# A change to a kernel

A Trainium2 kernel in Tile. Each change is traced through the code before it is run; then its result is given, and at the end why.

## The inputs

From the reference program:

~~~python
D_MODEL = 1024
BATCH = 1
SEQ = 512
DEPTH = 1
HEAD_DIM = 64
NA_HEADS = 8
NB_HEADS = 8
NB_KV_HEADS = 2
GRID_W = 64
NA_KH_MAX = 8
NA_KW = 16
WIN = 128
BLOCK = 128
ROPE_THETA = 10000.0
D_FF = 2816
EPS = 1e-6
WIDTH_A = NA_HEADS * HEAD_DIM
WIDTH_BQ = NB_HEADS * HEAD_DIM
WIDTH_BKV = NB_KV_HEADS * HEAD_DIM
D_IN = 3 * WIDTH_A + WIDTH_BQ + 2 * WIDTH_BKV + 2 * D_MODEL
SPLITS = (WIDTH_A, 2 * WIDTH_A, 3 * WIDTH_A,
          3 * WIDTH_A + WIDTH_BQ,
          3 * WIDTH_A + WIDTH_BQ + WIDTH_BKV,
          3 * WIDTH_A + WIDTH_BQ + 2 * WIDTH_BKV,
          3 * WIDTH_A + WIDTH_BQ + 2 * WIDTH_BKV + D_MODEL)
DEPTH_2 = 2
N_MIXERS = 2
CONV_K = 4
M_INNER = 2 * D_MODEL
M_HEADS = 4
M_DV = M_INNER // M_HEADS
M_DK = M_DV // 2
M_CHUNK = 64
R_WIDTH = 3 * D_MODEL // 2
R_BLOCKS = 8
R_BS = R_WIDTH // R_BLOCKS
LRU_C = 8.0
N_A = (DEPTH_2 + 1) // 2
N_B = DEPTH_2 // 2
_drawn_inputs = setup_inputs
def setup_inputs(seed=0):
    out = dict(first_inputs(seed))
    for name, value in second_inputs(seed + 1).items():
        if name != "x":
            out[name + "_2"] = value
    return out
def setup_inputs(seed=0):
    import zlib
    import numpy as np
    out = dict(_drawn_inputs(seed))
    spreads = {}
    factors = {'ffn1_norm': 3.975,
     'mix_norm': 8.0,
     'na_rpb': 5.038,
     'sink_logit': 8.0,
     'ffn2_norm': 4.755,
     'm_conv_b_2': 3.162,
     'm_b_i_2': 64.0,
     'm_skip_2': 3.59,
     'r_b_a_2': 55.734,
     'r_b_x_2': 29.102,
     'm_norm_w_2': 3.101}
    for name, (base, spread) in spreads.items():
        noise = np.random.default_rng([zlib.crc32(name.encode()), seed]).standard_normal(out[name].shape)
        drawn = base * np.exp(spread * noise) if base else spread * noise
        out[name] = __import__('jax').numpy.asarray(drawn.astype(out[name].dtype))
    for name, factor in factors.items():
        out[name] = (out[name] * factor).astype(out[name].dtype)
    return out
~~~

## The kernel

This version passes the check below.

~~~python
from contextlib import ExitStack
import concourse.bass as bass
import concourse.tile as tile
from concourse import mybir
from concourse.masks import make_identity
from concourse._compat import with_exitstack
F32 = mybir.dt.float32
F32R = mybir.dt.float32r
AF = mybir.ActivationFunctionType
ALU = mybir.AluOpType
PSUM = bass.MemoryType.PSUM
P = 128
T = 512
D = 1024
KD = D // P
FF = 2816
KF = FF // P
EPS = 1e-6
NEG = -1e30
BIG = 3e38
WU = 1024
VEC = {}
_n = 0
for _name, _w in (
    ("g1", 8), ("gm", 8), ("g2", 8), ("gf", 8), ("l0", 8), ("l1", 8), ("fin", 8),
    ("mcw", 64), ("mcb", 16), ("mnw", 16), ("msk", 16),
    ("rcw", 48), ("rcb", 12), ("rba", 12), ("rbx", 12), ("lam", 12),
    ("sink", 8), ("bi", 1), ("bf", 1),
):
    VEC[_name] = (_n, _w)
    _n += _w
NVEC = _n
@with_exitstack
def kernel_body(ctx: ExitStack, tc: tile.TileContext, a, out):
    nc = tc.nc
    V, S, G, PE = nc.vector, nc.scalar, nc.gpsimd, nc.tensor
    cp = ctx.enter_context(tc.tile_pool(name="cp", bufs=1))
    ap = ctx.enter_context(tc.tile_pool(name="ap", bufs=70))
    vp = ctx.enter_context(tc.tile_pool(name="vp", bufs=5))
    wp = ctx.enter_context(tc.tile_pool(name="wp", bufs=4))
    sp = ctx.enter_context(tc.tile_pool(name="sp", bufs=24))
    dp = ctx.enter_context(tc.tile_pool(name="dp", bufs=4))
    pp = ctx.enter_context(tc.tile_pool(name="pp", bufs=8, space=PSUM))
    def act_tile(dt=F32):
        return ap.tile([P, T], dt, tag="act", name="act")
    def bank():
        return pp.tile([P, T], F32, tag="bank", name="bank")
    def small(n):
        return sp.tile([P, 16], F32, tag="small", name="small")[:, :n]
    def f(t):
        return t.bitcast(F32)
    h = []
    for k in range(KD):
        t = act_tile()
        (S if k % 2 == 0 else G).dma_start(t, a["xT"][k * P : (k + 1) * P, :])
        h.append(t)
    vec = cp.tile([P, NVEC], F32, tag="vec", name="vec")
    G.dma_start(vec, a["vec"])
    def vc(name, i=0, n=None):
        o, w = VEC[name]
        return vec[:, o + i : o + i + (1 if n is None else n)]
    ident = cp.tile([P, P], F32, tag="ident", name="ident")
    make_identity(nc, ident)
    ones = cp.tile([P, T], F32, tag="ones", name="ones")
    V.memset(ones, 1.0)
    mhalf = cp.tile([P, 16], F32, tag="mhalf", name="mhalf")
    G.memset(mhalf, -0.5)
    def wload(src, cols=WU):
        raw = wp.tile([P, WU], F32, tag="raw", name="raw")
        nc.sync.dma_start(raw[:, :cols], src)
        hi = wp.tile([P, WU], F32R, tag="hi", name="hi")
        S.copy(hi[:, :cols], raw[:, :cols])
        lo = wp.tile([P, WU], F32R, tag="lo", name="lo")
        V.tensor_tensor(lo[:, :cols], raw[:, :cols], f(hi[:, :cols]), op=ALU.subtract)
        return hi, lo
    def mm3(ps, st, mv, start, stop):
        PE.matmul(ps, st[0], mv[0], start=start, stop=False)
        PE.matmul(ps, st[0], mv[1], start=False, stop=False)
        PE.matmul(ps, st[1], mv[0], start=False, stop=stop)
    def cut(pair, sl):
        return pair[0][:, sl], pair[1][:, sl]
    def split(x):
        hi = act_tile(F32R)
        S.copy(hi, x)
        lo = act_tile(F32R)
        V.tensor_tensor(lo, x, f(hi), op=ALU.subtract)
        return hi, lo
    def rowcol(t):
        return t.rearrange("p (r c) -> p r c", c=64)
    def colrow(t):
        return t.rearrange("p (c r) -> p r c", r=8)
    def operand(x, gain, perm=False):
        xs = []
        for k in range(KD):
            hi, lo = act_tile(F32R), act_tile(F32R)
            xi, hv, lv = (rowcol(x[k]), colrow(hi), colrow(lo)) if perm else (x[k], hi, lo)
            S.activation(hv, xi, AF.Copy, scale=gain[:, k : k + 1])
            V.scalar_tensor_tensor(lv, xi, gain[:, k : k + 1], f(hv), op0=ALU.mult, op1=ALU.subtract)
            xs.append((hi, lo))
        return xs
    def group(w, xs, ps=None, start=True, stop=True, base=0):
        if ps is None:
            ps = bank()
        n = len(xs)
        for k in range(n):
            c = (base + k) * P
            mm3(ps, cut(w, slice(c, c + P)), xs[k], start and k == 0, stop and k == n - 1)
        return ps
    def stats(x, perm=False):
        acc = None
        for k in range(KD):
            sq = act_tile()
            S.activation(sq, x[k], AF.Square)
            if k == KD - 1 and perm:
                t = act_tile()
                V.tensor_tensor(colrow(t), rowcol(sq), rowcol(acc), op=ALU.add)
                sq = t
            elif k:
                V.tensor_tensor(sq, sq, acc, op=ALU.add)
            acc = sq
        ps = bank()
        for b in range(4):
            PE.matmul(ps[:, b : b + 1], acc[:, b * P : (b + 1) * P], ones[:, :1], start=True, stop=True)
        ms = small(4)
        V.tensor_scalar(ms, ps[:, :4], 1.0 / D, EPS, op0=ALU.mult, op1=ALU.add)
        rs = small(4)
        G.tensor_tensor(rs, ms, mhalf[:, :4], op=ALU.pow)
        return rs, rows(rs)
    def rows(rs):
        ps = bank()
        for b in range(4):
            PE.matmul(ps[:, b * P : (b + 1) * P], rs[:, b : b + 1].to_broadcast([P, P]), ident, start=True, stop=True)
        rb = act_tile()
        V.tensor_copy(rb, ps)
        return rb
    def silu2(ps, rb):
        g = act_tile()
        V.tensor_tensor(g, ps, rb, op=ALU.mult)
        th = act_tile()
        S.activation(th, g, AF.Tanh, scale=0.5)
        s = act_tile()
        V.scalar_tensor_tensor(s, th, 1.0, g, op0=ALU.add, op1=ALU.mult)
        return s
    def ffn(x, gain, gu, dn):
        xs = operand(x, gain)
        _, rb = stats(x)
        pr = []
        for j in range(KF):
            pg = group(wload(gu[2 * j]), xs)
            pu = group(wload(gu[2 * j + 1]), xs)
            s = silu2(pg, rb)
            u = act_tile()
            V.tensor_tensor(u, pu, rb, op=ALU.mult)
            V.tensor_tensor(u, u, s, op=ALU.mult)
            pr.append(split(u))
        for o in range(KD):
            ps = bank()
            for k0 in range(0, KF, 8):
                k1 = min(KF, k0 + 8)
                w = wload(dn[o][:, k0 * P : k1 * P], (k1 - k0) * P)
                group(w, pr[k0:k1], ps, start=k0 == 0, stop=k1 == KF)
            V.scalar_tensor_tensor(x[o], ps, 0.25, x[o], op0=ALU.mult, op1=ALU.add)
    ffn(h, vc("g1", 0, 8), a["gu1"], a["dn1"])
    def mixer(x):
        xs = operand(x, vc("gm", 0, 8), perm=True)
        rs, rb = stats(x, perm=True)
        win = a["win"]
        qc, kc = [], []
        for i in range(4):
            ps = group(wload(win[i]), xs)
            t = act_tile()
            V.scalar_tensor_tensor(t, ps, 0.125, rb, op0=ALU.mult, op1=ALU.mult)
            qc.append(t)
        for i in range(4):
            ps = group(wload(win[4 + i]), xs)
            t = act_tile()
            V.tensor_tensor(t, ps, rb, op=ALU.mult)
            kc.append(t)
        vps = [bank() for _ in range(4)]
        for kk in range(4):
            w = wload(win[8 + kk])
            for b in range(4):
                for j in range(2):
                    k = 2 * kk + j
                    mm3(vps[b], cut(xs[k], slice(b * P, b * P + P)), cut(w, slice(j * T, (j + 1) * T)),
                        k == 0, k == KD - 1)
        va = []
        for b in range(4):
            t = act_tile()
            S.activation(t, vps[b], AF.Copy, scale=rs[:, b : b + 1])
            va.append(t)
        bias = []
        for i in range(6):
            t = act_tile()
            G.dma_start(t, a["bias"][i])
            bias.append(t)
        def softmax(ps, n, e, bt, nm, sm, i, init):
            sx = act_tile()
            V.tensor_tensor_reduce(sx[:, :n], ps, bt, scale=-1.0, scalar=init, op0=ALU.add, op1=ALU.min,
                                   accum_out=nm[:, i : i + 1])
            S.activation(e, sx[:, :n], AF.Exp, bias=nm[:, i : i + 1], scale=-1.0, accum_out=sm[:, i : i + 1])
        def diag(r):
            d = dp.tile([P, P], F32, tag="diag", name="diag")
            G.tensor_scalar(d, ident, r, None, op0=ALU.mult)
            return d
        ya = []
        for i in range(4):
            po = bank()
            for hf in range(2):
                for e in range(2):
                    ro = slice(64 * e, 64 * e + 64)
                    hd = slice((2 * i + e) * 64, (2 * i + e) * 64 + 64)
                    wid = (256, 256) if hf == 0 else (256, 128)
                    tot = sum(wid)
                    ps = bank()
                    for j in range(2):
                        b = 2 * hf + j
                        pj = ps[:, 256 * j : 256 * j + wid[j]]
                        if b < 3:
                            PE.matmul(pj, qc[i][ro, 64 + 128 * b : 192 + 128 * b], kc[i][ro, 128 * b : 128 * b + 256],
                                      start=True, stop=True)
                        else:
                            PE.matmul(pj[0:64], qc[i][ro, 0:64], kc[i][ro, 0:128], start=True, stop=True)
                            PE.matmul(pj[64:128], qc[i][ro, 448:512], kc[i][ro, 384:512], start=True, stop=True)
                    nm, sm, rc = small(2), small(2), small(2)
                    pm = act_tile()
                    for j in range(2):
                        if 2 * hf + j < 3:
                            bt = bias[i][:, e * 256 : e * 256 + 256]
                        else:
                            bt = bias[4 + i // 2][:, (2 * (i % 2) + e) * 128 : (2 * (i % 2) + e) * 128 + 128]
                        c = slice(256 * j, 256 * j + wid[j])
                        softmax(ps[:, c], wid[j], pm[:, c], bt, nm, sm, j, BIG)
                    V.reciprocal(rc, sm)
                    pt = bank()
                    dg = [diag(rc[:, j : j + 1]) for j in range(2)]
                    for c in range(0, tot, P):
                        PE.matmul(pt[:, c : c + P], pm[:, c : c + P], dg[c // 256], start=True, stop=True)
                    ptc = act_tile()
                    S.copy(ptc[:, :tot], pt[:, :tot])
                    for j in range(2):
                        b = 2 * hf + j
                        if b < 3:
                            for kb in range(2):
                                c = 256 * j + kb * P
                                PE.matmul(po[ro, 64 + 128 * b : 192 + 128 * b], va[b + kb][:, hd], ptc[:, c : c + P],
                                          start=kb == 0, stop=kb == 1)
                        else:
                            PE.matmul(po[ro, 0:64], va[0][:, hd], ptc[:, 256:320], start=True, stop=True)
                            PE.matmul(po[ro, 448:512], va[3][:, hd], ptc[:, 320:384], start=True, stop=True)
            ya.append(split(po))
        cos, sin = act_tile(), act_tile()
        G.dma_start(cos, a["rope"][0])
        G.dma_start(sin, a["rope"][1])
        def rope(ps, scale):
            t = act_tile()
            V.scalar_tensor_tensor(rowcol(t), colrow(ps), scale, colrow(rb), op0=ALU.mult, op1=ALU.mult)
            r = act_tile()
            for q in range(4):
                s = q ^ 1
                nc.sync.dma_start(r[32 * q : 32 * q + 32, :], t[32 * s : 32 * s + 32, :])
            V.tensor_tensor(r, r, sin, op=ALU.mult)
            V.tensor_tensor(t, t, cos, op=ALU.mult)
            V.tensor_tensor(t, t, r, op=ALU.add)
            return t
        kb_ = rope(group(wload(win[16]), xs), 1.0)
        qb = [rope(group(wload(win[12 + i]), xs), 0.125) for i in range(4)]
        ps = group(wload(win[17]), xs)
        t = act_tile()
        V.tensor_tensor(rowcol(t), colrow(ps), colrow(rb), op=ALU.mult)
        pv = bank()
        for b in range(4):
            PE.transpose(pv[:, b * P : (b + 1) * P], t[:, b * P : (b + 1) * P], ident)
        vb = act_tile()
        S.copy(vb, pv)
        def gate(i):
            ps = group(wload(win[i]), xs)
            g = act_tile()
            V.tensor_tensor(g, ps, rb, op=ALU.mult)
            S.activation(g, g, AF.Tanh, scale=0.5)
            return g
        ga = [gate(18 + o) for o in range(KD)]
        mask = act_tile()
        V.memset(mask[:, :384], 0.0)
        G.affine_select(mask[:, 0:128], mask[:, 0:128], pattern=[[1, 128]], compare_op=ALU.is_ge, fill=NEG,
                        base=0, channel_multiplier=-1)
        G.affine_select(mask[:, 256:384], mask[:, 256:384], pattern=[[-1, 128]], compare_op=ALU.is_ge, fill=NEG,
                        base=0, channel_multiplier=1)
        nsink = small(8)
        V.tensor_scalar(nsink, vc("sink", 0, 8), -1.0, None, op0=ALU.mult)
        yb = [(act_tile(F32R), act_tile(F32R)) for _ in range(4)]
        for nb in range(4):
            b0, b1 = max(0, nb - 1), min(4, nb + 2)
            n = (b1 - b0) * P
            mo = (b0 - nb + 1) * P
            po = bank()
            for g in range(2):
                ro = slice(64 * g, 64 * g + 64)
                nm, sm = small(4), small(4)
                es = []
                for i in range(4):
                    ps = bank()
                    PE.matmul(ps[:, :n], qb[i][ro, nb * P : nb * P + P], kb_[ro, b0 * P : b1 * P],
                              start=True, stop=True)
                    e = act_tile()
                    softmax(ps[:, :n], n, e[:, :n], mask[:, mo : mo + n], nm, sm, i,
                            nsink[:, 4 * g + i : 4 * g + i + 1])
                    es.append(e)
                rc = small(4)
                V.tensor_tensor(rc, nm, vc("sink", 4 * g, 4), op=ALU.add)
                S.activation(rc, rc, AF.Exp)
                V.tensor_tensor(rc, rc, sm, op=ALU.add)
                V.reciprocal(rc, rc)
                dg = [diag(rc[:, i : i + 1]) for i in range(4)]
                for kb in range(b0, b1):
                    pt = bank()
                    for i in range(4):
                        c = (kb - b0) * P
                        PE.matmul(pt[:, i * P : (i + 1) * P], es[i][:, c : c + P], dg[i], start=True, stop=True)
                    ptc = act_tile()
                    S.copy(ptc, pt)
                    PE.matmul(po[ro, :], vb[:, kb * P + 64 * g : kb * P + 64 * g + 64], ptc,
                              start=kb == b0, stop=kb == b1 - 1)
            for i in range(4):
                hv, lv = (colrow(z)[:, 2 * nb : 2 * nb + 2, :] for z in yb[i])
                pi = rowcol(po)[:, 2 * i : 2 * i + 2, :]
                S.copy(hv, pi)
                V.tensor_tensor(lv, pi, f(hv), op=ALU.subtract)
        gb = [gate(26 + o) for o in range(KD)]
        for br, gt, y in ((a["wba"], ga, ya), (a["wbb"], gb, yb)):
            for o2 in range(4):
                w = wload(br[o2])
                for j in range(2):
                    o = 2 * o2 + j
                    ps = group(w, y, base=4 * j)
                    V.scalar_tensor_tensor(gt[o], gt[o], 1.0, ps, op0=ALU.add, op1=ALU.mult)
        mg = []
        for o in range(KD):
            V.tensor_tensor(ga[o], ga[o], gb[o], op=ALU.add)
            mg.append(split(ga[o]))
        for o in range(KD):
            ps = group(wload(a["wout"][o]), mg)
            V.scalar_tensor_tensor(rowcol(x[o]), colrow(ps), 0.5, rowcol(x[o]), op0=ALU.mult, op1=ALU.add)
    mixer(h)
    ffn(h, vc("g2", 0, 8), a["gu2"], a["dn2"])
    def mlstm(x):
        g0 = small(8)
        V.tensor_tensor(g0, vc("gf", 0, 8), vc("l0", 0, 8), op=ALU.mult)
        xs = operand(x, g0)
        rs1, rb1 = stats(x)
        for k in range(KD):
            V.scalar_tensor_tensor(x[k], x[k], vc("gf", k), rb1, op0=ALU.mult, op1=ALU.mult)
        rs2, rb2 = stats(x)
        rs = small(4)
        V.tensor_tensor(rs, rs1, rs2, op=ALU.mult)
        rsh = small(4)
        V.tensor_scalar(rsh, rs, 0.5, None, op0=ALU.mult)
        rb = act_tile()
        V.tensor_tensor(rb, rb1, rb2, op=ALU.mult)
        nwh = small(16)
        V.tensor_scalar(nwh, vc("mnw", 0, 16), 0.5, None, op0=ALU.mult)
        skq = small(16)
        V.tensor_scalar(skq, vc("msk", 0, 16), 0.25, None, op0=ALU.mult)
        ps = group(wload(a["mif"]), xs)
        R = slice(0, 4)
        def row():
            return act_tile()[R, :]
        it, ft = row(), row()
        V.tensor_tensor(it, ps[0:4, :], rb[0:4, :], op=ALU.mult)
        V.tensor_scalar(it, it, vc("bi")[R], None, op0=ALU.add)
        V.tensor_tensor(ft, ps[32:36, :], rb[32:36, :], op=ALU.mult)
        V.tensor_scalar(ft, ft, vc("bf")[R], None, op0=ALU.add)
        t = row()
        V.scalar_tensor_tensor(t, ft, -1.0, ft, op0=ALU.mult, op1=ALU.max)
        S.activation(t, t, AF.Exp, scale=-1.0)
        l = log1p(t, row)
        V.scalar_tensor_tensor(ft, ft, 0.0, l, op0=ALU.min, op1=ALU.subtract)
        ct = row()
        V.tensor_tensor_scan(ct, ones[R, :], ft, 0.0, op0=ALU.mult, op1=ALU.add)
        gt = row()
        V.tensor_tensor(gt, it, ct, op=ALU.subtract)
        cm = row()
        V.tensor_tensor_scan(cm, ones[R, :], gt, 0.0, op0=ALU.mult, op1=ALU.max)
        mt = row()
        V.tensor_tensor(mt, ct, cm, op=ALU.add)
        ps = bank()
        for b in range(4):
            PE.transpose(ps[:, 4 * b : 4 * b + 4], gt[:, b * P : (b + 1) * P], ident[R, R])
            PE.transpose(ps[:, 16 + 4 * b : 20 + 4 * b], mt[:, b * P : (b + 1) * P], ident[R, R])
        gT = small(16)
        V.tensor_copy(gT, ps[:, 0:16])
        em = small(16)
        S.activation(em, ps[:, 16:32], AF.Exp, scale=-1.0)
        ys = []
        for hd in range(4):
            mh = a["mh"][hd]
            xm, xc2, xcs = [], [], []
            for j in range(4):
                ps = group(wload(mh[j]), xs)
                t = act_tile()
                V.tensor_tensor(t, ps, rb, op=ALU.mult)
                xm.append(split(t))
                c = conv(t, "mcw", 16, "mcb", 4 * hd + j)
                th = act_tile()
                S.activation(th, c, AF.Tanh, scale=0.5)
                V.scalar_tensor_tensor(c, th, 1.0, c, op0=ALU.add, op1=ALU.mult)
                xc2.append(c)
                xcs.append(split(c))
            vps = [bank() for _ in range(4)]
            for kk in range(2):
                w = wload(mh[14 + kk])
                for b in range(4):
                    for j in range(2):
                        k = 2 * kk + j
                        mm3(vps[b], cut(xm[k], slice(b * P, b * P + P)), cut(w, slice(j * T, (j + 1) * T)),
                            k == 0, k == 3)
            vt = []
            for b in range(4):
                t = vp.tile([P, T + 8], F32, tag="v", name="v")
                S.copy(t[:, :T], vps[b])
                G.memset(t[:, T : T + 1], 1.0)
                vt.append(t)
            qk = []
            for i in range(2):
                w = wload(mh[12 + i])
                w3 = tuple(z.rearrange("p (k m) -> p k m", k=4) for z in w)
                for m in range(2):
                    ps = bank()
                    for k in range(4):
                        mm3(ps, tuple(z[:, k, m * P : (m + 1) * P] for z in w3), xcs[k], k == 0, k == 3)
                    t = act_tile()
                    S.activation(t, ps, AF.Copy, scale=(1.0 / 32, 0.5)[i])
                    qk.append(t)
            z2 = []
            for j in range(4):
                z2.append(silu2(group(wload(mh[4 + j]), xs), rb))
            ops = [bank() for _ in range(4)]
            for kk in range(4):
                w = wload(mh[8 + kk])
                for b in range(4):
                    for j in range(2):
                        k = 2 * kk + j
                        mm3(ops[b], cut(xs[k], slice(b * P, b * P + P)), cut(w, slice(j * T, (j + 1) * T)),
                            k == 0, k == KD - 1)
            ot = []
            for b in range(4):
                t = act_tile()
                S.activation(t, ops[b], AF.Tanh, scale=rsh[:, b : b + 1])
                ot.append(t)
            ps = bank()
            PE.matmul(ps, ident[R, hd : hd + 1].to_broadcast([4, P]), cm, start=True, stop=True)
            cb = act_tile()
            V.tensor_copy(cb, ps)
            sm = []
            for s in range(4):
                n = T - s * P
                ps = bank()
                for k in range(2):
                    PE.matmul(ps[:, :n], qk[2 + k][:, s * P : s * P + P], qk[k][:, s * P :], start=k == 0, stop=k == 1)
                e = act_tile()
                V.tensor_scalar(e[:, :n], cb[:, s * P :], gT[:, 4 * s + hd : 4 * s + hd + 1], 0.0,
                                op0=ALU.subtract, op1=ALU.max)
                S.activation(e[:, :n], e[:, :n], AF.Exp, scale=-1.0)
                G.affine_select(e[:, :P], e[:, :P], pattern=[[1, P]], compare_op=ALU.is_ge, fill=0.0,
                                base=0, channel_multiplier=-1)
                V.tensor_tensor(e[:, :n], ps[:, :n], e[:, :n], op=ALU.mult)
                sm.append(e)
            s1, s2, dn, ss = small(4), small(4), small(4), small(4)
            qp = []
            for b in range(4):
                pa, pb = bank(), bank()
                for s in range(b + 1):
                    st = sm[s][:, (b - s) * P : (b - s) * P + P]
                    PE.matmul(pa[:, :256], st, vt[s][:, 0:256], start=s == 0, stop=s == b)
                    PE.matmul(pb[:, :257], st, vt[s][:, 256:513], start=s == 0, stop=s == b)
                V.tensor_copy(dn[:, b : b + 1], pb[:, 256:257])
                t = ot[b]
                V.scalar_tensor_tensor(t[:, :256], t[:, :256], 1.0, pa[:, :256], op0=ALU.add, op1=ALU.mult,
                                       accum_out=s1[:, b : b + 1])
                V.scalar_tensor_tensor(t[:, 256:], t[:, 256:], 1.0, pb[:, :256], op0=ALU.add, op1=ALU.mult,
                                       accum_out=s2[:, b : b + 1])
                qp.append(t)
            V.tensor_tensor(s1, s1, s2, op=ALU.add)
            V.tensor_scalar(s1, s1, -1.0 / T, None, op0=ALU.mult)
            for b in range(4):
                t = act_tile()
                S.activation(t, qp[b], AF.Square, bias=s1[:, b : b + 1], accum_out=ss[:, b : b + 1])
            w_ = small(4)
            V.scalar_tensor_tensor(dn, dn, -1.0, dn, op0=ALU.mult, op1=ALU.max)
            V.tensor_tensor(dn, dn, em.rearrange("p (b h) -> p h b", h=4)[:, hd, :], op=ALU.max)
            V.reciprocal(w_, dn)
            V.tensor_scalar(w_, w_, 0.5, None, op0=ALU.mult)
            V.tensor_tensor(ss, ss, w_, op=ALU.mult)
            V.tensor_tensor(ss, ss, w_, op=ALU.mult)
            V.tensor_scalar(ss, ss, 1.0 / T, EPS, op0=ALU.mult, op1=ALU.add)
            G.tensor_tensor(ss, ss, mhalf[:, :4], op=ALU.pow)
            V.tensor_tensor(w_, w_, ss, op=ALU.mult)
            for b in range(4):
                V.tensor_scalar(qp[b], qp[b], s1[:, b : b + 1], w_[:, b : b + 1], op0=ALU.add, op1=ALU.mult)
            for j in range(4):
                ps = bank()
                for b in range(4):
                    PE.transpose(ps[:, b * P : (b + 1) * P], qp[b][:, j * P : (j + 1) * P], ident)
                i = 4 * hd + j
                S.activation(xc2[j], xc2[j], AF.Copy, scale=skq[:, i : i + 1])
                V.scalar_tensor_tensor(xc2[j], ps, nwh[:, i : i + 1], xc2[j], op0=ALU.mult, op1=ALU.add)
                V.tensor_tensor(xc2[j], xc2[j], z2[j], op=ALU.mult)
                ys.append(split(xc2[j]))
            if hd % 2 == 1:
                for o in range(KD):
                    ps = group(wload(a["mo"][hd // 2][o]), ys)
                    V.tensor_tensor(x[o], ps, x[o], op=ALU.add)
                ys = []
    def log1p(y, mk):
        z = mk()
        V.tensor_scalar(z, y, 2.0, None, op0=ALU.add)
        V.reciprocal(z, z)
        V.tensor_tensor(z, z, y, op=ALU.mult)
        z2 = mk()
        V.tensor_tensor(z2, z, z, op=ALU.mult)
        p = mk()
        V.tensor_scalar(p, z2, 1.0 / 19, None, op0=ALU.mult)
        for d in range(17, 1, -2):
            V.scalar_tensor_tensor(p, p, 1.0 / d, z2, op0=ALU.add, op1=ALU.mult)
        V.scalar_tensor_tensor(p, p, 1.0, z, op0=ALU.add, op1=ALU.mult)
        V.tensor_scalar(p, p, 2.0, None, op0=ALU.mult)
        return p
    def conv(t, w, nt, b, i):
        c = act_tile()
        V.tensor_scalar(c, t, vc(w, 3 * nt + i), vc(b, i), op0=ALU.mult, op1=ALU.add)
        for j in range(2, -1, -1):
            s = 3 - j
            V.scalar_tensor_tensor(c[:, s:], t[:, : T - s], vc(w, j * nt + i), c[:, s:], op0=ALU.mult, op1=ALU.add)
        return c
    mlstm(h)
    def rglru(x):
        xs = operand(x, vc("l1", 0, 8))
        _, rb = stats(x)
        bah, bxh = small(12), small(12)
        V.tensor_scalar(bah, vc("rba", 0, 12), 0.5, None, op0=ALU.mult)
        V.tensor_scalar(bxh, vc("rbx", 0, 12), 0.5, None, op0=ALU.mult)
        lam = vc("lam", 0, 12)
        t = small(12)
        V.scalar_tensor_tensor(t, lam, -1.0, lam, op0=ALU.mult, op1=ALU.max)
        S.activation(t, t, AF.Exp, scale=-1.0)
        l = log1p(t, lambda: small(12))
        spl = small(12)
        V.tensor_scalar(spl, lam, -1.0, 0.0, op0=ALU.mult, op1=ALU.max)
        V.tensor_tensor(spl, spl, l, op=ALU.add)
        sp4, sp2 = small(12), small(12)
        V.tensor_scalar(sp4, spl, -4.0, None, op0=ALU.mult)
        V.tensor_scalar(sp2, spl, 2.0, None, op0=ALU.mult)
        blocks = ((0, 0), (1, 0), (0, 1), (1, 1), (2, 1), (1, 2), (2, 2))
        ys = []
        for p in range(4):
            xc, xcs = [], []
            for j in range(3):
                i = 3 * p + j
                ps = group(wload(a["rxr"][i]), xs)
                t = act_tile()
                V.tensor_tensor(t, ps, rb, op=ALU.mult)
                c = conv(t, "rcw", 12, "rcb", i)
                xc.append(c)
                xcs.append(split(c))
            z2 = [silu2(group(wload(a["rg"][3 * p + j]), xs), rb) for j in range(3)]
            gates = []
            for gi in range(2):
                w = wload(a["rgate"][p][gi], 7 * P)
                pss = []
                for m in range(3):
                    ps = bank()
                    bl = [n for n in range(7) if blocks[n][1] == m]
                    for n in bl:
                        mm3(ps, cut(w, slice(n * P, n * P + P)), xcs[blocks[n][0]], n == bl[0], n == bl[-1])
                    th = act_tile()
                    i = 3 * p + m
                    S.activation(th, ps, AF.Tanh, bias=(bah, bxh)[gi][:, i : i + 1], scale=0.5)
                    pss.append(th)
                gates.append(pss)
            tqs, avs = [], []
            for j in range(3):
                i = 3 * p + j
                av = act_tile()
                S.activation(av, gates[0][j], AF.Exp, bias=sp4[:, i : i + 1], scale=sp4[:, i : i + 1])
                tq = gates[0][j]
                S.activation(tq, gates[0][j], AF.Tanh, bias=sp2[:, i : i + 1], scale=sp2[:, i : i + 1])
                tqs.append(tq)
                avs.append(av)
            for j in range(3):
                S.activation(tqs[j], tqs[j], AF.Sqrt)
            for j in range(3):
                u = gates[1][j]
                V.scalar_tensor_tensor(u, u, 1.0, xc[j], op0=ALU.add, op1=ALU.mult)
                V.scalar_tensor_tensor(tqs[j], avs[j], 1.0, tqs[j], op0=ALU.add, op1=ALU.mult)
                V.tensor_tensor(u, u, tqs[j], op=ALU.mult)
                hs = tqs[j]
                V.tensor_tensor_scan(hs, avs[j], u, 0.0, op0=ALU.mult, op1=ALU.add)
                V.tensor_tensor(hs, hs, z2[j], op=ALU.mult)
                ys.append(split(hs))
            if p % 2 == 1:
                for o in range(KD):
                    ps = group(wload(a["ro"][p // 2][o], 6 * P), ys)
                    V.scalar_tensor_tensor(x[o], ps, 0.25, x[o], op0=ALU.mult, op1=ALU.add)
                ys = []
    rglru(h)
    _, rb = stats(h)
    for k in range(KD):
        t = act_tile()
        V.scalar_tensor_tensor(t, h[k], vc("fin", k), rb, op0=ALU.mult, op1=ALU.mult)
        (nc.sync if k % 2 == 0 else S).dma_start(out[k * P : (k + 1) * P, :], t)
def layouts(inputs):
    import numpy as np
    i = {k: np.asarray(v) for k, v in inputs.items()}
    def kt(w):
        k, m = w.shape
        return np.ascontiguousarray(w.reshape(k // P, P, m).transpose(1, 0, 2)).reshape(P, -1)
    def cols(w):
        return [kt(w[:, c : c + P]) for c in range(0, w.shape[1], P)]
    def kpairs(w):
        return [kt(w[k : k + 2 * P]) for k in range(0, w.shape[0], 2 * P)]
    a = {"xT": np.ascontiguousarray(i["x"][0].T)}
    for n in ("1", "2"):
        g, u = cols(i[f"ffn{n}_w_gate"][0]), cols(i[f"ffn{n}_w_up"][0])
        a["gu" + n] = np.stack([w for p in zip(g, u) for w in p])
        a["dn" + n] = np.stack(cols(i[f"ffn{n}_w_down"][0]))
    w = i["w_in"][0]
    perm = np.concatenate([np.r_[64 * h : 64 * h + 64, 256 + 64 * h : 256 + 64 * h + 64] for h in range(4)])
    a["win"] = np.stack(
        cols(w[:, 0:512]) + cols(w[:, 512:1024]) + kpairs(w[:, 1024:1536])
        + cols(w[:, 1536:2048][:, perm]) + cols(w[:, 2048:2304]) + cols(w[:, 2304:]))
    def two(w):
        c = cols(w)
        return np.stack([np.concatenate(c[j : j + 2], axis=1) for j in range(0, 8, 2)])
    a["wba"] = two(i["w_branch_a"][0])
    a["wbb"] = two(i["w_branch_b"][0][perm])
    a["wout"] = np.stack(cols(i["w_out"][0]))
    rpb = i["na_rpb"][0]
    r = np.arange(8)
    ro = r[None, :] - r[:, None] + 7
    c, y = np.arange(16), np.arange(32)
    co = y[None, :] - c[:, None] + 7
    ok = (y[None, :] >= c[:, None]) & (y[None, :] <= c[:, None] + 15)
    b = rpb[:, ro[None, :, None, :], np.where(ok, co, 0)[:, None, :, None]]
    b = np.where(ok[None, :, None, :, None], b, np.float32(NEG)).reshape(8, P, 256)
    b1 = b.reshape(4, 2, P, 256).transpose(0, 2, 1, 3).reshape(4, P, 512)
    ce, ye = np.r_[0:8, 56:64], np.arange(16)
    co = (np.where(ce < 8, 0, 48)[:, None] + ye[None, :]) - ce[:, None] + 15
    e = rpb[:, ro[None, :, None, :], co[:, None, :, None]].reshape(8, P, P)
    b2 = e.reshape(2, 4, P, P).transpose(0, 2, 1, 3).reshape(2, P, 512)
    a["bias"] = np.concatenate([b1, b2])
    half = 32
    inv = np.float32(10000.0) ** (-np.arange(half, dtype=np.float32) / np.float32(half))
    ang = np.arange(T, dtype=np.float32)[:, None] * inv[None, :].astype(np.float32)
    cos, sin = np.cos(ang).T, np.sin(ang).T
    a["rope"] = np.stack([np.concatenate([cos] * 4), np.concatenate([-sin, sin, -sin, sin])]).astype(np.float32)
    mw = i["m_w_in_2"][0]
    mif = np.zeros((D, P), np.float32)
    mif[:, 0:4] = mw[:, 6144:6148]
    mif[:, 32:36] = mw[:, 6148:6152]
    a["mif"] = kt(mif)
    a["mh"] = np.stack([
        np.stack(
            cols(mw[:, 512 * h : 512 * h + 512]) + cols(mw[:, 2048 + 512 * h : 2560 + 512 * h])
            + kpairs(mw[:, 4096 + 512 * h : 4608 + 512 * h])
            + [kt(i["m_w_q_2"][0, h]), kt(i["m_w_k_2"][0, h])] + kpairs(i["m_w_v_2"][0, h]))
        for h in range(4)])
    mo = i["m_w_out_2"][0]
    a["mo"] = np.stack([np.stack(cols(mo[:1024])), np.stack(cols(mo[1024:]))])
    rw = i["r_w_in_2"][0]
    a["rxr"] = np.stack(cols(rw[:, :1536]))
    a["rg"] = np.stack(cols(rw[:, 1536:]))
    blocks = ((0, 0), (1, 0), (0, 1), (1, 1), (2, 1), (1, 2), (2, 2))
    gt = []
    for p in range(4):
        for n in ("r_w_a_2", "r_w_x_2"):
            m = np.zeros((384, 384), np.float32)
            m[:192, :192] = i[n][0, 2 * p]
            m[192:, 192:] = i[n][0, 2 * p + 1]
            gt.append(np.concatenate([m[k * P : (k + 1) * P, c * P : (c + 1) * P] for k, c in blocks], axis=1))
    a["rgate"] = np.stack(gt).reshape(4, 2, P, 7 * P)
    rwo = i["r_w_out_2"][0]
    a["ro"] = np.stack([np.stack(cols(rwo[:768])), np.stack(cols(rwo[768:]))])
    def pv(v):
        return v.reshape(-1, P).T
    def head4(v):
        o = np.zeros((P, 1), np.float32)
        o[:4, 0] = v
        return o
    parts = {
        "g1": pv(i["ffn1_norm"][0]), "gm": pv(i["mix_norm"][0]), "g2": pv(i["ffn2_norm"][0]),
        "gf": pv(i["final_norm"]), "l0": pv(i["ln_g_2"][0]), "l1": pv(i["ln_g_2"][1]), "fin": pv(i["final_g_2"]),
        "mcw": np.concatenate([pv(i["m_conv_w_2"][0, j]) for j in range(4)], axis=1),
        "mcb": pv(i["m_conv_b_2"][0]), "mnw": pv(i["m_norm_w_2"][0]), "msk": pv(i["m_skip_2"][0]),
        "rcw": np.concatenate([pv(i["r_conv_w_2"][0, j]) for j in range(4)], axis=1),
        "rcb": pv(i["r_conv_b_2"][0]), "rba": pv(i["r_b_a_2"][0]), "rbx": pv(i["r_b_x_2"][0]),
        "lam": pv(i["r_lam_2"][0]), "sink": np.tile(i["sink_logit"][0][None, :], (P, 1)),
        "bi": head4(i["m_b_i_2"][0]), "bf": head4(i["m_b_f_2"][0]),
    }
    a["vec"] = np.concatenate([parts[n] for n in VEC], axis=1)
    return {k: np.ascontiguousarray(v) for k, v in a.items()}
def kernel(**inputs):
    import numpy as np
    import concourse.bacc as bacc
    from concourse.bass_utils import run_bass_kernel_spmd
    nc = bacc.Bacc("TRN2", target_bir_lowering=False, num_devices=1)
    lay = layouts(inputs)
    arrays = {f"in_{k}_dram": v for k, v in lay.items()}
    args = {
        k: nc.dram_tensor(f"in_{k}_dram", v.shape, mybir.dt.from_np(v.dtype), kind="ExternalInput").ap()
        for k, v in lay.items()
    }
    out = nc.dram_tensor("out_0_dram", (D, T), F32, kind="ExternalOutput").ap()
    with tile.TileContext(nc) as tc:
        kernel_body(tc, args, out)
    r = run_bass_kernel_spmd(nc, [arrays], core_ids=[0])
    got = r.results[0]["out_0_dram"]
    return np.ascontiguousarray(got.T)[None]
~~~

## The check

Each version is built for the chip and then run in the instruction-level simulator with its race detector on. The run must end, and the outputs must be finite and agree with the reference within bounds. A version can fail by a data race, a semaphore race, a deadlock, NaN or inf, wrong values, a read of memory that it has not written, or a refusal by the build. The simulator fills memory that was never written with NaN and refuses most reads of bytes that still belong to an earlier tile. Tile gives a tile its slot at its first write; tiles of one tag take their slots in the order in which the code first writes them, while other ready work may be reordered; a deadlock over slots is found when the kernel is built.

## Change 1, to the kernel above

~~~diff
--- before.py
+++ after.py
@@ -35,27 +35,34 @@
     nc = tc.nc
     V, S, G, PE = nc.vector, nc.scalar, nc.gpsimd, nc.tensor
     cp = ctx.enter_context(tc.tile_pool(name="cp", bufs=1))
-    ap = ctx.enter_context(tc.tile_pool(name="ap", bufs=70))
+    ap = ctx.enter_context(tc.tile_pool(name="ap", bufs=50))
     vp = ctx.enter_context(tc.tile_pool(name="vp", bufs=5))
     wp = ctx.enter_context(tc.tile_pool(name="wp", bufs=4))
     sp = ctx.enter_context(tc.tile_pool(name="sp", bufs=24))
     dp = ctx.enter_context(tc.tile_pool(name="dp", bufs=4))
-    pp = ctx.enter_context(tc.tile_pool(name="pp", bufs=8, space=PSUM))
+    rp = ctx.enter_context(tc.tile_pool(name="rp", bufs=2))
+    xp = ctx.enter_context(tc.tile_pool(name="xp", bufs=18))
+    pp = ctx.enter_context(tc.tile_pool(name="pp", bufs=4, space=PSUM))
+    qp = ctx.enter_context(tc.tile_pool(name="qp", bufs=4, space=PSUM))
     def act_tile(dt=F32):
         return ap.tile([P, T], dt, tag="act", name="act")
     def bank():
         return pp.tile([P, T], F32, tag="bank", name="bank")
+    def ctile(dt=F32):
+        return xp.tile([P, T], dt, tag="chain", name="chain")
+    def cbank():
+        return qp.tile([P, T], F32, tag="cbank", name="cbank")
     def small(n):
         return sp.tile([P, 16], F32, tag="small", name="small")[:, :n]
     def f(t):
         return t.bitcast(F32)
+    vec = cp.tile([P, NVEC], F32, tag="vec", name="vec")
+    S.dma_start(vec, a["vec"])
     h = []
     for k in range(KD):
         t = act_tile()
-        (S if k % 2 == 0 else G).dma_start(t, a["xT"][k * P : (k + 1) * P, :])
+        S.dma_start(t, a["xT"][k * P : (k + 1) * P, :])
         h.append(t)
-    vec = cp.tile([P, NVEC], F32, tag="vec", name="vec")
-    G.dma_start(vec, a["vec"])
     def vc(name, i=0, n=None):
         o, w = VEC[name]
         return vec[:, o + i : o + i + (1 if n is None else n)]
@@ -79,10 +86,10 @@
         PE.matmul(ps, st[1], mv[0], start=False, stop=stop)
     def cut(pair, sl):
         return pair[0][:, sl], pair[1][:, sl]
-    def split(x):
-        hi = act_tile(F32R)
+    def split(x, mk=act_tile):
+        hi = mk(F32R)
         S.copy(hi, x)
-        lo = act_tile(F32R)
+        lo = mk(F32R)
         V.tensor_tensor(lo, x, f(hi), op=ALU.subtract)
         return hi, lo
     def rowcol(t):
@@ -106,33 +113,37 @@
             c = (base + k) * P
             mm3(ps, cut(w, slice(c, c + P)), xs[k], start and k == 0, stop and k == n - 1)
         return ps
-    def stats(x, perm=False):
+    def sumsq(x, perm=False, gain=None):
         acc = None
         for k in range(KD):
-            sq = act_tile()
-            S.activation(sq, x[k], AF.Square)
+            sq = ctile()
+            S.activation(sq, x[k], AF.Square, scale=1.0 if gain is None else gain[:, k : k + 1])
             if k == KD - 1 and perm:
-                t = act_tile()
+                t = ctile()
                 V.tensor_tensor(colrow(t), rowcol(sq), rowcol(acc), op=ALU.add)
                 sq = t
             elif k:
                 V.tensor_tensor(sq, sq, acc, op=ALU.add)
             acc = sq
-        ps = bank()
+        ps = cbank()
         for b in range(4):
             PE.matmul(ps[:, b : b + 1], acc[:, b * P : (b + 1) * P], ones[:, :1], start=True, stop=True)
-        ms = small(4)
-        V.tensor_scalar(ms, ps[:, :4], 1.0 / D, EPS, op0=ALU.mult, op1=ALU.add)
+        return ps[:, :4]
+    def rstd(ms):
         rs = small(4)
-        G.tensor_tensor(rs, ms, mhalf[:, :4], op=ALU.pow)
-        return rs, rows(rs)
+        V.tensor_scalar(rs, ms, 1.0 / D, EPS, op0=ALU.mult, op1=ALU.add)
+        G.tensor_tensor(rs, rs, mhalf[:, :4], op=ALU.pow)
+        return rs
     def rows(rs):
-        ps = bank()
+        ps = cbank()
         for b in range(4):
             PE.matmul(ps[:, b * P : (b + 1) * P], rs[:, b : b + 1].to_broadcast([P, P]), ident, start=True, stop=True)
-        rb = act_tile()
+        rb = rp.tile([P, T], F32, tag="rb", name="rb")
         V.tensor_copy(rb, ps)
         return rb
+    def stats(x, perm=False):
+        rs = rstd(sumsq(x, perm))
+        return rs, rows(rs)
     def silu2(ps, rb):
         g = act_tile()
         V.tensor_tensor(g, ps, rb, op=ALU.mult)
@@ -144,22 +155,21 @@
     def ffn(x, gain, gu, dn):
         xs = operand(x, gain)
         _, rb = stats(x)
-        pr = []
-        for j in range(KF):
-            pg = group(wload(gu[2 * j]), xs)
-            pu = group(wload(gu[2 * j + 1]), xs)
-            s = silu2(pg, rb)
-            u = act_tile()
-            V.tensor_tensor(u, pu, rb, op=ALU.mult)
-            V.tensor_tensor(u, u, s, op=ALU.mult)
-            pr.append(split(u))
-        for o in range(KD):
-            ps = bank()
-            for k0 in range(0, KF, 8):
-                k1 = min(KF, k0 + 8)
+        for k0 in range(0, KF, 8):
+            k1 = min(KF, k0 + 8)
+            pr = []
+            for j in range(k0, k1):
+                pg = group(wload(gu[2 * j]), xs)
+                pu = group(wload(gu[2 * j + 1]), xs)
+                s = silu2(pg, rb)
+                u = act_tile()
+                V.tensor_tensor(u, pu, rb, op=ALU.mult)
+                V.tensor_tensor(u, u, s, op=ALU.mult)
+                pr.append(split(u))
+            for o in range(KD):
                 w = wload(dn[o][:, k0 * P : k1 * P], (k1 - k0) * P)
-                group(w, pr[k0:k1], ps, start=k0 == 0, stop=k1 == KF)
-            V.scalar_tensor_tensor(x[o], ps, 0.25, x[o], op0=ALU.mult, op1=ALU.add)
+                ps = group(w, pr)
+                V.scalar_tensor_tensor(x[o], ps, 0.25, x[o], op0=ALU.mult, op1=ALU.add)
     ffn(h, vc("g1", 0, 8), a["gu1"], a["dn1"])
     def mixer(x):
         xs = operand(x, vc("gm", 0, 8), perm=True)
@@ -195,7 +205,7 @@
             G.dma_start(t, a["bias"][i])
             bias.append(t)
         def softmax(ps, n, e, bt, nm, sm, i, init):
-            sx = act_tile()
+            sx = ctile()
             V.tensor_tensor_reduce(sx[:, :n], ps, bt, scale=-1.0, scalar=init, op0=ALU.add, op1=ALU.min,
                                    accum_out=nm[:, i : i + 1])
             S.activation(e, sx[:, :n], AF.Exp, bias=nm[:, i : i + 1], scale=-1.0, accum_out=sm[:, i : i + 1])
@@ -205,14 +215,14 @@
             return d
         ya = []
         for i in range(4):
-            po = bank()
+            po = cbank()
             for hf in range(2):
                 for e in range(2):
                     ro = slice(64 * e, 64 * e + 64)
                     hd = slice((2 * i + e) * 64, (2 * i + e) * 64 + 64)
                     wid = (256, 256) if hf == 0 else (256, 128)
                     tot = sum(wid)
-                    ps = bank()
+                    ps = cbank()
                     for j in range(2):
                         b = 2 * hf + j
                         pj = ps[:, 256 * j : 256 * j + wid[j]]
@@ -223,7 +233,7 @@
                             PE.matmul(pj[0:64], qc[i][ro, 0:64], kc[i][ro, 0:128], start=True, stop=True)
                             PE.matmul(pj[64:128], qc[i][ro, 448:512], kc[i][ro, 384:512], start=True, stop=True)
                     nm, sm, rc = small(2), small(2), small(2)
-                    pm = act_tile()
+                    pm = ctile()
                     for j in range(2):
                         if 2 * hf + j < 3:
                             bt = bias[i][:, e * 256 : e * 256 + 256]
@@ -232,11 +242,11 @@
                         c = slice(256 * j, 256 * j + wid[j])
                         softmax(ps[:, c], wid[j], pm[:, c], bt, nm, sm, j, BIG)
                     V.reciprocal(rc, sm)
-                    pt = bank()
+                    pt = cbank()
                     dg = [diag(rc[:, j : j + 1]) for j in range(2)]
                     for c in range(0, tot, P):
                         PE.matmul(pt[:, c : c + P], pm[:, c : c + P], dg[c // 256], start=True, stop=True)
-                    ptc = act_tile()
+                    ptc = ctile()
                     S.copy(ptc[:, :tot], pt[:, :tot])
                     for j in range(2):
                         b = 2 * hf + j
@@ -248,7 +258,7 @@
                         else:
                             PE.matmul(po[ro, 0:64], va[0][:, hd], ptc[:, 256:320], start=True, stop=True)
                             PE.matmul(po[ro, 448:512], va[3][:, hd], ptc[:, 320:384], start=True, stop=True)
-            ya.append(split(po))
+            ya.append(split(po, ctile))
         cos, sin = act_tile(), act_tile()
         G.dma_start(cos, a["rope"][0])
         G.dma_start(sin, a["rope"][1])
@@ -347,16 +357,20 @@
         g0 = small(8)
         V.tensor_tensor(g0, vc("gf", 0, 8), vc("l0", 0, 8), op=ALU.mult)
         xs = operand(x, g0)
-        rs1, rb1 = stats(x)
+        s1 = sumsq(x)
+        s2 = sumsq(x, gain=vc("gf", 0, 8))
+        rs1 = rstd(s1)
+        ms = small(4)
+        V.tensor_tensor(ms, rs1, rs1, op=ALU.mult)
+        V.tensor_tensor(ms, ms, s2, op=ALU.mult)
+        rs = rstd(ms)
+        V.tensor_tensor(rs, rs, rs1, op=ALU.mult)
+        rsh = small(4)
+        V.tensor_scalar(rsh, rs, 0.5, None, op0=ALU.mult)
+        rb = rows(rs)
+        rb1 = rows(rs1)
         for k in range(KD):
             V.scalar_tensor_tensor(x[k], x[k], vc("gf", k), rb1, op0=ALU.mult, op1=ALU.mult)
-        rs2, rb2 = stats(x)
-        rs = small(4)
-        V.tensor_tensor(rs, rs1, rs2, op=ALU.mult)
-        rsh = small(4)
-        V.tensor_scalar(rsh, rs, 0.5, None, op0=ALU.mult)
-        rb = act_tile()
-        V.tensor_tensor(rb, rb1, rb2, op=ALU.mult)
         nwh = small(16)
         V.tensor_scalar(nwh, vc("mnw", 0, 16), 0.5, None, op0=ALU.mult)
         skq = small(16)
@@ -364,7 +378,7 @@
         ps = group(wload(a["mif"]), xs)
         R = slice(0, 4)
         def row():
-            return act_tile()[R, :]
+            return ctile()[R, :]
         it, ft = row(), row()
         V.tensor_tensor(it, ps[0:4, :], rb[0:4, :], op=ALU.mult)
         V.tensor_scalar(it, it, vc("bi")[R], None, op0=ALU.add)
@@ -383,7 +397,7 @@
         V.tensor_tensor_scan(cm, ones[R, :], gt, 0.0, op0=ALU.mult, op1=ALU.max)
         mt = row()
         V.tensor_tensor(mt, ct, cm, op=ALU.add)
-        ps = bank()
+        ps = cbank()
         for b in range(4):
             PE.transpose(ps[:, 4 * b : 4 * b + 4], gt[:, b * P : (b + 1) * P], ident[R, R])
             PE.transpose(ps[:, 16 + 4 * b : 20 + 4 * b], mt[:, b * P : (b + 1) * P], ident[R, R])
@@ -447,17 +461,17 @@
                 t = act_tile()
                 S.activation(t, ops[b], AF.Tanh, scale=rsh[:, b : b + 1])
                 ot.append(t)
-            ps = bank()
+            ps = cbank()
             PE.matmul(ps, ident[R, hd : hd + 1].to_broadcast([4, P]), cm, start=True, stop=True)
-            cb = act_tile()
+            cb = ctile()
             V.tensor_copy(cb, ps)
             sm = []
             for s in range(4):
                 n = T - s * P
-                ps = bank()
+                ps = cbank()
                 for k in range(2):
                     PE.matmul(ps[:, :n], qk[2 + k][:, s * P : s * P + P], qk[k][:, s * P :], start=k == 0, stop=k == 1)
-                e = act_tile()
+                e = ctile()
                 V.tensor_scalar(e[:, :n], cb[:, s * P :], gT[:, 4 * s + hd : 4 * s + hd + 1], 0.0,
                                 op0=ALU.subtract, op1=ALU.max)
                 S.activation(e[:, :n], e[:, :n], AF.Exp, scale=-1.0)
@@ -468,7 +482,7 @@
             s1, s2, dn, ss = small(4), small(4), small(4), small(4)
             qp = []
             for b in range(4):
-                pa, pb = bank(), bank()
+                pa, pb = cbank(), cbank()
                 for s in range(b + 1):
                     st = sm[s][:, (b - s) * P : (b - s) * P + P]
                     PE.matmul(pa[:, :256], st, vt[s][:, 0:256], start=s == 0, stop=s == b)
@@ -483,7 +497,7 @@
             V.tensor_tensor(s1, s1, s2, op=ALU.add)
             V.tensor_scalar(s1, s1, -1.0 / T, None, op0=ALU.mult)
             for b in range(4):
-                t = act_tile()
+                t = ctile()
                 S.activation(t, qp[b], AF.Square, bias=s1[:, b : b + 1], accum_out=ss[:, b : b + 1])
             w_ = small(4)
             V.scalar_tensor_tensor(dn, dn, -1.0, dn, op0=ALU.mult, op1=ALU.max)
@@ -498,19 +512,21 @@
             for b in range(4):
                 V.tensor_scalar(qp[b], qp[b], s1[:, b : b + 1], w_[:, b : b + 1], op0=ALU.add, op1=ALU.mult)
             for j in range(4):
-                ps = bank()
+                ps = cbank()
                 for b in range(4):
                     PE.transpose(ps[:, b * P : (b + 1) * P], qp[b][:, j * P : (j + 1) * P], ident)
                 i = 4 * hd + j
                 S.activation(xc2[j], xc2[j], AF.Copy, scale=skq[:, i : i + 1])
                 V.scalar_tensor_tensor(xc2[j], ps, nwh[:, i : i + 1], xc2[j], op0=ALU.mult, op1=ALU.add)
                 V.tensor_tensor(xc2[j], xc2[j], z2[j], op=ALU.mult)
-                ys.append(split(xc2[j]))
-            if hd % 2 == 1:
-                for o in range(KD):
-                    ps = group(wload(a["mo"][hd // 2][o]), ys)
+                ys.append(split(xc2[j], ctile))
+            for o2 in range(4):
+                w = wload(a["mo"][hd][o2])
+                for j in range(2):
+                    ps = group(w, ys, base=4 * j)
+                    o = 2 * o2 + j
                     V.tensor_tensor(x[o], ps, x[o], op=ALU.add)
-                ys = []
+            ys = []
     def log1p(y, mk):
         z = mk()
         V.tensor_scalar(z, y, 2.0, None, op0=ALU.add)
@@ -665,7 +681,7 @@
             + [kt(i["m_w_q_2"][0, h]), kt(i["m_w_k_2"][0, h])] + kpairs(i["m_w_v_2"][0, h]))
         for h in range(4)])
     mo = i["m_w_out_2"][0]
-    a["mo"] = np.stack([np.stack(cols(mo[:1024])), np.stack(cols(mo[1024:]))])
+    a["mo"] = np.stack([two(mo[512 * h : 512 * h + 512]) for h in range(4)])
     rw = i["r_w_in_2"][0]
     a["rxr"] = np.stack(cols(rw[:, :1536]))
     a["rg"] = np.stack(cols(rw[:, 1536:]))
~~~

### Trace

1. Hunks in order.
 - Pools: tag "act" goes from 70 to 50 slots. New are `rp` (2), `xp` (18, tag "chain") and `qp` (4 PSUM banks, tag "cbank"); `pp` goes from 8 to 4. The loads of `vec` and `xT` all go to `S`, with `vec` first.
 - `split` takes an allocator argument.
 - `stats` becomes `sumsq`, `rstd` and `rows`, which use `ctile`, `cbank` and `rp`.
 - `ffn` runs in k-chunks of 8, 8 and 6, and adds each chunk into `x[o]`.
 - Mixer, branch A: `sx`, `pm`, `ptc` and `ya` move to "chain"; `po`, `ps` and `pt` move to "cbank". `softmax` is shared with branch B, so `sx` there moves too.
 - mLSTM: both sums of squares are taken up front. Rows, decay tiles and `ys` move to "chain", several banks to "cbank". `mo` is consumed per head, and `layouts` reshapes it.

2. SBUF space. Before: 70 x 2048 B for "act". After: (50 + 18 + 2) x 2048 B, the same 143360 B, with all other pools unchanged. The sum does not grow. PSUM is 4 + 4 = 8 banks of 2 KiB, which is what the Trainium skill gives per partition in its PSUM page. Space closes.

3. Names and layout. `mlstm` has a local `qp = []`, but `cbank` closes over `kernel_body`'s `qp`, so no clash arises. `two` is defined before `a["mo"]`. `two(mo[512*h : 512*h+512])` gives 8 column blocks of [128, 512], joined in pairs to 4 of [128, 1024]. `group(w, ys, base=4 * j)` with 4 pairs reads columns 512j to 512j+511. That agrees.

4. Are the new operands legal? `V.tensor_tensor(ms, ms, s2, op=ALU.mult)` has one PSUM input, which VectorE may take. `rstd(ms)` reads SBUF or PSUM on VectorE, and the GpSimd `pow` sees only `rs` and `mhalf`, both SBUF. `S.activation(sq, ..., scale=gain[:, k : k + 1])` is a [P, 1] pointer scale. All are legal.

5. Is the mLSTM algebra right? With r1 = rstd(sum x²), the second mean is r1² · sum (gf·x)² / D, as r1 is constant per token. `ms = rs1 * rs1 * s2`, then `rstd(ms)`, then times `rs1`, matches the old rs1·rs2. `s2` is taken before `x[k]` is rescaled. This closes.

6. "act" slots in `ffn`. `h` holds 8, `xs` 16: 24. At the last j of a chunk `pr` holds 14, and g, th, s, u plus hi and lo add 6: 44. The first chunk's `pr` frees after its 8 down groups, and these need no new "act" tile. This fits 50.

7. "act" slots in branch A of the mixer. `h` 8, `xs` 16, `qc` 4, `kc` 4, `va` 4, `bias` 6: 42. The inner tiles are now "chain": `ya` grows to 8, and `pm`, two `sx` and `ptc` add 4, which is 12 of 18. "cbank" holds `po`, `ps`, `pt` with one spare. This fits.

8. "act" slots through rope and the gates. After branch A, `qc`, `kc`, `va` and `bias` can be freed, leaving 24. `cos`, `sin`, `t` and `r` are transient. What remains is `kb_` 1, `qb` 4, `vb` 1, `ga` 8 and `mask` 1: 24 + 15 = 39. This fits too.

9. Do the tiles of branch B fit on top of 39? The diff leaves these lines alone: `e = act_tile()`, `ptc = act_tile()` and `yb = [(act_tile(F32R), act_tile(F32R)) for _ in range(4)]`, all from "act". At nb = 0, g = 0, four `e` make 43 and `ptc` makes 44. They free before g = 1 is finished with, and g = 1 repeats. At the end of nb = 0, `S.copy(hv, pi)` and `V.tensor_tensor(lv, pi, f(hv), ...)` make the first writes to all 8 `yb` tiles. They take slots then, and keep them until `group(w, y, base=4 * j)` in the merge. Once the `e` and `ptc` of nb = 0 are gone, 39 + 8 = 47 slots are held.

10. nb = 1, g = 0: `es` needs four tiles, first written by the Exp in `softmax`. With 47 held, i = 0, 1, 2 take the last three slots: 50. For i = 3 there is no slot unless something frees first.

11. Can e0, e1 or e2 free? Their only readers are `PE.matmul(pt[:, i * P : (i + 1) * P], es[i][:, c : c + P], dg[i], ...)`. `dg[i]` is `diag(rc[...])`, and `rc` follows `V.tensor_tensor(rc, rc, sm, op=ALU.add)` over all four columns of `sm`. Column 3 of `sm` is the `accum_out` of the very Exp that writes e3. So none of e0 to e2 can be read before e3 has a slot.

12. Can any of the 47 free? Each group in turn:
 - `h` is read and written in `mixer`'s last loop.
 - `xs` is last read by `gb = [gate(26 + o) for o in range(KD)]`. Each gate there first-writes its own "act" tile `g`, in code order after e3, and even the matmuls feeding it sit behind a `bank()` that those writes must drain. Eight gate results cannot drain through four banks without "act" slots, so `xs` stays.
 - `qb` and `kb_` are read through nb = 3, as is `vb`; `mask` too.
 - `ga` is read in the merge, after branch B.
 - `yb` is written again at nb = 1, 2 and 3.

 All 47 wait on work behind e3. The cycle is: e3 waits for a slot; the slots wait for readers; the readers wait for e3.

13. Could reordering help? First writes of one tag keep code order, and `yb` of nb = 0 comes before `es` of nb = 1. No other "act" tile stands between. In the earlier version the same point needed 47 + 8 (`ya`) + 4 plus small transients, under 70. The move of `ya` to "chain" saved 8, but the pool lost 20.

14. Remaining places, briefly. In mLSTM, `cbank` for `s1` and `s2` holds two while `rows` needs others: four suffice. "chain" holds `cm` plus `cb`, four `e`, and `ys` 8, which is within 18. In `log1p` rows the live count is below 10. These do not come before the stall in branch B.

15. Weighing. Values, operands and space close; no race is visible, as Tile makes the waits. The "act" pool needs 51 slots at nb = 1, g = 0, i = 3 and has 50, on every schedule that keeps first-write order. The forecast is a slot deadlock found when the kernel is built.

Verdict before the run: it deadlocks (chance of passing: 4 in 100).

### Result

The version deadlocked.

~~~text
DeadlockException: Deadlock detected!
Tile hi_4700 (needed by I-4701, InstTensorCopy from kernel.py::79) is waiting for a slot of tag 'hi' (without tag= or offset=, a tile's tag is its name) of pool 'wp' (bufs=4); all of that tag's slots are held by hi_4564, hi_4598, hi_4632, hi_4666.
Tile raw_4834 (needed by I-4835, InstDMACopy from kernel.py::77) is waiting for a slot of tag 'raw' (without tag= or offset=, a tile's tag is its name) of pool 'wp' (bufs=4); all of that tag's slots are held by raw_4698, raw_4732, raw_4766, raw_4800.
Tile act_4196 (needed by I-4199, InstActivation from kernel.py::211) is waiting for a slot of tag 'act' (without tag= or offset=, a tile's tag is its name) of pool 'ap' (bufs=50); all of that tag's slots are held by act_101, act_2552, act_2553, act_2556, act_2557, act_2560, act_2561, act_2564, act_2565, act_2568, act_2569, act_2572, act_2573, act_2576, act_2577, act_2580, act_2581, act_3550, act_3591, act_3632, act_3673, act_3714, act_3762, act_3795, act_3829, act_3863, act_3897, act_3931, act_3965, act_3999, act_4033, act_4036, act_4046, act_4047, act_4048, act_4049, act_4050, act_4051, act_4 [cut]
If the tiles on a line above must be live at the same time, raise bufs= for their tag or give some of them another tag.
  line 729, in kernel: with tile.TileContext(nc) as tc:
~~~

## Trying a fix

Steps 9 to 12 found it: act_4196, needed by the Activation I-4199 at line 211, is branch B's fourth score tile, refused because all 50 "act" slots are held. The hi_4700 and raw_4834 lines likely follow. The repair must take `e` off "act".

~~~diff
--- before.py
+++ after.py
@@ -313,5 +313,5 @@
                     PE.matmul(ps[:, :n], qb[i][ro, nb * P : nb * P + P], kb_[ro, b0 * P : b1 * P],
                               start=True, stop=True)
-                    e = act_tile()
+                    e = ctile()
                     softmax(ps[:, :n], n, e[:, :n], mask[:, mo : mo + n], nm, sm, i,
                             nsink[:, 4 * g + i : 4 * g + i + 1])
~~~

With `e` on "chain", branch B peaks there at 8 for `ya`, 4 for `es` and 1 for `sx`: 13 of 18. "act" peaks at 47 plus `ptc`, 48 of 50. Later, `h`, `xs`, `ga`, `yb` and seven tiles of `gb` make 47, and an odd `p` in `rglru` reaches 48. No pool grows. The remaining risk is a fault in the mLSTM rewrite that the deadlock hid, or a miscount in those narrow margins. Chance of passing: 90 in 100.

The patched version passed the check.

The pass confirms that taking `e` off "act" ends the deadlock; the patched version was not run on a chip. It cures the fault. "The repair must take `e` off "act"" is false: moving `mask` and `ptc` instead would leave 46 + 4 = 50. The try's 48 for an odd `p` in `rglru` is too high: it counts all of `xcs` beside all six gate tiles. In code order the most is 46, at the first tile of the second gate: `h` 8, `xs` 16, `ys` 6, `xc` 3, `xcs` 6, `z2` 3 and gate tiles 4. On "chain" branch B's count rises from 9 (`ya` 8 and `sx` 1) to 13, so the patch gives up four spare slots there, and no part of the change.

## Why change 1 failed

The rule, from the text of the check: a tile takes its slot at its first write, in code order within a tag. A batch none of whose members can be read before its last one is written therefore needs slots for all of them at once, on top of what later work still reads. Before the change, `bufs=70` protected these lines.

On a chip. The build stops while the instructions are being ordered, so no program exists and nothing reaches a chip.

The trace in hindsight. The forecast before the run was right, and by the right cause: steps 9 to 12, which decide the case, hold.

Step 13 is false in "47 + 8 (`ya`) + 4 plus small transients": it omits the earlier `rb`, an `act_tile()` live through the mixer, so 47 + 8 + 1 + 4 = 60, still under 70.

Step 14 is false in "`cbank` for `s1` and `s2` holds two while `rows` needs others": both sums are consumed on the way to `rs`, before `rows(rs)`, so none is held.

The pass of the patched version settles the doubts over "chain", "cbank" and the algebra in the simulator, since its patch leaves change 1's pool sizes and algebra alone and adds one user to "chain". It also shows that branch B runs on the four banks of "bank".

To carry over. When a change lowers a shared tag's `bufs` and moves only some users to another pool, recount the live tiles at each remaining user, including outputs first written inside a loop and kept across its trips. Check too whether a batch of tiles can free any member before the last one is written.
